# FFN first step: sum-of-squares columns moved into the spare part of the product banks, and the last tile's operand sums handed over in smaller parts

A Trainium2 kernel in raw Bass, reviewed for correctness before it was run.

## The reference

~~~python
import jax, jax.numpy as jnp
from jax import lax
import numpy as np
D_MODEL = 1024
BATCH = 1
SEQ = 1024
DEPTH = 2
DEC_BATCH = 8
DEC_SEQ = 1
PAST_LEN = 2048
PAGE_SIZE = 128
N_MIXERS = 2
N_ATTN_LAYERS = (DEPTH + 1) // 2
N_CONV_LAYERS = DEPTH // 2
N_HEADS = 16
HEAD_DIM = D_MODEL // N_HEADS
CONV_WIDTH = 3
D_FF = -(-8 * D_MODEL // (3 * 256)) * 256
Q_BLOCK = 128
RMS_EPS = 1e-6
FORGET_BIAS_INIT = 3.0
NEG_INF = -1e30
kernel_name = "fox_shortconv_hybrid_step"
def rmsnorm(x, g):
    xf = x.astype(jnp.float32)
    y = xf * lax.rsqrt(jnp.mean(xf * xf, axis=-1, keepdims=True) + RMS_EPS)
    return (y * g.astype(jnp.float32)).astype(x.dtype)
def swiglu(x, w_in, w_out):
    g, u = jnp.split(x @ w_in, 2, axis=-1)
    return (jax.nn.silu(g) * u) @ w_out
def fox_project(h, w_qkvf, b_f):
    B, T, _ = h.shape
    proj = h @ w_qkvf
    q, k, v, f = jnp.split(proj, [D_MODEL, 2 * D_MODEL, 3 * D_MODEL], axis=-1)
    q = q.reshape(B, T, N_HEADS, HEAD_DIM)
    k = k.reshape(B, T, N_HEADS, HEAD_DIM)
    v = v.reshape(B, T, N_HEADS, HEAD_DIM)
    logf = jax.nn.log_sigmoid((f + b_f).astype(jnp.float32))
    return q, k, v, logf
def fox_attend(q, cum_q, q_pos, k, v, cum_kT, k_pos):
    s = jnp.einsum('bqhd,bkhd->bhqk', q, k).astype(jnp.float32) * (HEAD_DIM ** -0.5)
    s = s + jnp.transpose(cum_q, (0, 2, 1))[..., None] - cum_kT[:, :, None, :]
    mask = k_pos[None, :] <= q_pos[:, None]
    s = jnp.where(mask[None, None], s, NEG_INF)
    p = jax.nn.softmax(s, axis=-1)
    return jnp.einsum('bhqk,bkhd->bqhd', p.astype(v.dtype), v)
def fox_prompt(q, k, v, logf):
    B, S, H, Dh = q.shape
    cum = jnp.cumsum(logf, axis=1)
    cum_kT = jnp.transpose(cum, (0, 2, 1))
    nb = S // Q_BLOCK
    qb = jnp.transpose(q.reshape(B, nb, Q_BLOCK, H, Dh), (1, 0, 2, 3, 4))
    cb = jnp.transpose(cum.reshape(B, nb, Q_BLOCK, H), (1, 0, 2, 3))
    starts = jnp.arange(nb, dtype=jnp.int32) * Q_BLOCK
    k_pos = jnp.arange(S, dtype=jnp.int32)
    def block(args):
        q_i, c_i, s0 = args
        q_pos = s0 + jnp.arange(Q_BLOCK, dtype=jnp.int32)
        return fox_attend(q_i, c_i, q_pos, k, v, cum_kT, k_pos)
    o = lax.map(block, (qb, cb, starts))
    return jnp.transpose(o, (1, 0, 2, 3, 4)).reshape(B, S, H * Dh)
def fox_sample(q, k, v, logf, ck, cv, clogf, page_table):
    DB, T, H, Dh = q.shape
    n_pages = page_table.shape[1]
    past = n_pages * PAGE_SIZE
    k_past = ck[page_table].reshape(DB, past, H, Dh)
    v_past = cv[page_table].reshape(DB, past, H, Dh)
    lf_past = clogf[page_table].reshape(DB, past, H).astype(jnp.float32)
    cum_past = jnp.cumsum(lf_past, axis=1)
    cum_new = cum_past[:, -1:] + jnp.cumsum(logf, axis=1)
    k_all = jnp.concatenate([k_past, k.astype(k_past.dtype)], axis=1)
    v_all = jnp.concatenate([v_past, v.astype(v_past.dtype)], axis=1)
    cum_kT = jnp.transpose(jnp.concatenate([cum_past, cum_new], axis=1), (0, 2, 1))
    q_pos = past + jnp.arange(T, dtype=jnp.int32)
    k_pos = jnp.arange(past + T, dtype=jnp.int32)
    o = fox_attend(q, cum_new, q_pos, k_all, v_all, cum_kT, k_pos)
    return o.reshape(DB, T, H * Dh)
def short_conv_mixer(h, prev, w_in, conv_k, w_out):
    T = h.shape[1]
    b, c, u = jnp.split(h @ w_in, 3, axis=-1)
    cu = c * u
    buf = jnp.concatenate([prev.astype(cu.dtype), cu], axis=1)
    y = conv_k[0] * buf[:, 0:T]
    for j in range(1, CONV_WIDTH):
        y = y + conv_k[j] * buf[:, j:j + T]
    return (b * y) @ w_out, buf[:, -(CONV_WIDTH - 1):]
def setup_inputs(seed: int = 0) -> dict:
    key = jax.random.key(seed)
    ks = jax.random.split(key, 24)
    n_pages = PAST_LEN // PAGE_SIZE
    n_used = DEC_BATCH * n_pages
    n_pool = n_used + (n_used + 3) // 4
    f32 = jnp.float32
    nrm = lambda k, shape, scale: jax.random.normal(k, shape, f32) * scale
    page_table = jax.random.permutation(ks[6], n_pool)[:n_used].reshape(DEC_BATCH, n_pages).astype(jnp.int32)
    return {
        "x_prompt": nrm(ks[0], (BATCH, SEQ, D_MODEL), 1.0),
        "x_sample": nrm(ks[1], (DEC_BATCH, DEC_SEQ, D_MODEL), 1.0),
        "cache_k": nrm(ks[2], (N_ATTN_LAYERS, n_pool, PAGE_SIZE, N_HEADS, HEAD_DIM), 1.0),
        "cache_v": nrm(ks[3], (N_ATTN_LAYERS, n_pool, PAGE_SIZE, N_HEADS, HEAD_DIM), 1.0),
        "cache_logf": jax.nn.log_sigmoid(FORGET_BIAS_INIT + nrm(ks[4], (N_ATTN_LAYERS, n_pool, PAGE_SIZE, N_HEADS), 1.0)),
        "state_conv": nrm(ks[5], (N_CONV_LAYERS, DEC_BATCH, CONV_WIDTH - 1, D_MODEL), 1.0),
        "page_table": page_table,
        "norm_mix": 1.0 + nrm(ks[7], (DEPTH, D_MODEL), 0.02),
        "norm_ffn": 1.0 + nrm(ks[8], (DEPTH, D_MODEL), 0.02),
        "w_ffn_in": nrm(ks[9], (DEPTH, D_MODEL, 2 * D_FF), D_MODEL ** -0.5),
        "w_ffn_out": nrm(ks[10], (DEPTH, D_FF, D_MODEL), D_FF ** -0.5),
        "norm_final": 1.0 + nrm(ks[11], (D_MODEL,), 0.02),
        "attn_w_qkvf": nrm(ks[12], (N_ATTN_LAYERS, D_MODEL, 3 * D_MODEL + N_HEADS), D_MODEL ** -0.5),
        "attn_b_f": FORGET_BIAS_INIT + nrm(ks[13], (N_ATTN_LAYERS, N_HEADS), 0.1),
        "attn_w_o": nrm(ks[14], (N_ATTN_LAYERS, D_MODEL, D_MODEL), D_MODEL ** -0.5),
        "conv_w_in": nrm(ks[15], (N_CONV_LAYERS, D_MODEL, 3 * D_MODEL), D_MODEL ** -0.5),
        "conv_kernel": nrm(ks[16], (N_CONV_LAYERS, CONV_WIDTH, D_MODEL), CONV_WIDTH ** -0.5),
        "conv_w_out": nrm(ks[17], (N_CONV_LAYERS, D_MODEL, D_MODEL), D_MODEL ** -0.5),
    }
def reference(x_prompt, x_sample, cache_k, cache_v, cache_logf, state_conv, page_table,
              norm_mix, norm_ffn, w_ffn_in, w_ffn_out, norm_final,
              attn_w_qkvf, attn_b_f, attn_w_o, conv_w_in, conv_kernel, conv_w_out):
    yp, ys = x_prompt, x_sample
    kp_l, vp_l, lp_l, ks_l, vs_l, ls_l, cp_l, cs_l = [], [], [], [], [], [], [], []
    for i in range(DEPTH):
        hp = rmsnorm(yp, norm_mix[i])
        hs = rmsnorm(ys, norm_mix[i])
        li = i // N_MIXERS
        if i % N_MIXERS == 0:
            qp, kp, vp, lfp = fox_project(hp, attn_w_qkvf[li], attn_b_f[li])
            qs, ks_, vs_, lfs = fox_project(hs, attn_w_qkvf[li], attn_b_f[li])
            mp = fox_prompt(qp, kp, vp, lfp) @ attn_w_o[li]
            ms = fox_sample(qs, ks_, vs_, lfs, cache_k[li], cache_v[li], cache_logf[li], page_table) @ attn_w_o[li]
            kp_l.append(kp); vp_l.append(vp); lp_l.append(lfp)
            ks_l.append(ks_); vs_l.append(vs_); ls_l.append(lfs)
        else:
            zeros_prev = jnp.zeros((yp.shape[0], CONV_WIDTH - 1, D_MODEL), yp.dtype)
            mp, cpn = short_conv_mixer(hp, zeros_prev, conv_w_in[li], conv_kernel[li], conv_w_out[li])
            ms, csn = short_conv_mixer(hs, state_conv[li], conv_w_in[li], conv_kernel[li], conv_w_out[li])
            cp_l.append(cpn); cs_l.append(csn)
        yp = yp + mp
        ys = ys + ms
        yp = yp + swiglu(rmsnorm(yp, norm_ffn[i]), w_ffn_in[i], w_ffn_out[i])
        ys = ys + swiglu(rmsnorm(ys, norm_ffn[i]), w_ffn_in[i], w_ffn_out[i])
    y_prompt = rmsnorm(yp, norm_final)
    y_sample = rmsnorm(ys, norm_final)
    return (y_prompt, y_sample,
            jnp.stack(kp_l), jnp.stack(vp_l), jnp.stack(lp_l),
            jnp.stack(ks_l), jnp.stack(vs_l), jnp.stack(ls_l),
            jnp.stack(cp_l), jnp.stack(cs_l))
_drawn_inputs = setup_inputs
def setup_inputs(seed=0):
    import zlib
    import numpy as np
    out = dict(_drawn_inputs(seed))
    spreads = {}
    factors = {}
    for name, (base, spread) in spreads.items():
        noise = np.random.default_rng([zlib.crc32(name.encode()), seed]).standard_normal(out[name].shape)
        drawn = base * np.exp(spread * noise) if base else spread * noise
        out[name] = __import__('jax').numpy.asarray(drawn.astype(out[name].dtype))
    for name, factor in factors.items():
        out[name] = (out[name] * factor).astype(out[name].dtype)
    return out
~~~

## The kernel before

This version passed the check below.

Parts that the change does not touch are left out, as marked.

~~~python
from contextlib import ExitStack, contextmanager
import concourse.bass as bass
from concourse import mybir
F32 = mybir.dt.float32
F32R = mybir.dt.float32r
BF16 = mybir.dt.bfloat16
I32 = mybir.dt.int32
ALU = mybir.AluOpType
ACT = mybir.ActivationFunctionType
X_AXIS = mybir.AxisListType.X
P = 128
NEG_INF = -1e30
RMS_EPS = 1e-6
class Count:
    def __init__(self, semaphore, step=1):
        self.sem, self.step, self.value, self.ups = semaphore, step, 0, 0
    def up(self):
        self.value = self.value + self.step
        self.ups += 1
        return self.value
@contextmanager
def counted_loop(engine, start, end, per):
# ... lines 23 to 37 left out
):
    _, S, D = x_prompt.shape
    NSEQ = x_sample.shape[0]
    _, POOL, PAGE, H, DH = cache_k.shape
    NPG = page_table.shape[1]
    DFF = w_ffn_out.shape[1]
    T = S + NSEQ
    KT = D // P
    TT = S // P
    NB = 3
    TB = T // NB
    BANK = 512
    NPAIR = H // 2
    QS = DH ** -0.5
    NPAGES = NSEQ * NPG
    KSLOT, VSLOT = 3, 3
    HID = DFF // P
    HN, HK = T // 2, KT // 2
    COMBO = [1, 0, 3, 2, 5, 6, 4]
    PAIRBANK = [0, 1, 2, 3, 0, 2, 3]
    FIRST_HI, FIRST, STEADY = [0, 1, 3, 2, 4, 5, 6], [0, 1, 2, 3, 4, 5, 6], [0, 1, 3, 4, 2, 5, 6]
    FIRST_SUMS, STEADY_SUMS = [1, 3, 2, 5], [1, 2, 3, 5]
    PASS = [range(0, 2), range(2, 8)]
    MSEQ = [0, 4, 1, 5, 2, 6, 3, 7]
    UNITS = [(7, 0), (7, 1), (6, 0), (6, 1), (5, 0), (5, 1), (4, 0), (4, 1), (3, 0), (2, 0), (1, 0), (0, 0)]
    BLOCKS = [(3, 0), (3, 1), (3, 2), (3, 3), (2, 0), (2, 1), (2, 2), (1, 0), (1, 1), (0, 0)]
    NSLOT, NUNIT, NBLK, TURN = 15, 12, 10, 5
    FILL = [[4, 6, 6, 5, 5, 2, 2, 2, 2, 2, 2, 2, 2, 3, 3]] * 6
    FILL += [[4, 6, 6, 5, 5, 2, 2, 2, 2, 2, 2, 2, 2, 1, 1], [4, 4, 4] + [0] * 12]
    TURN_V = [2] * 7 + [3]
    BASE, PACE = 8, 14
    KEYS = [2, 2, 3, 4, 4, 5, 6, 6, 7, 8, 8, 9, 10, 10, 11, 12]
    VALS = [4, 5, 5, 6, 7, 7, 8, 8, 9, 9, 10, 11, 11, 12, 12, 13]
    FRONT_KEYS = 6
    KEY_AT = [-1] * FRONT_KEYS + [0, 0, 1, 2, 2, 3, 4, 4, 5, 6]
    KEY_AT += [BASE + PACE * (b - 1) + g for b in range(1, NSEQ) for g in KEYS]
    NPROJ = 3 * KT
    VAL_AT = [-1] * (2 * KT) + [0, 1, 2, 3, 4, 5, 6, 7]
    VAL_AT += [BASE + PACE * b + g for b in range(NSEQ) for g in VALS]
    LAST_OF = {3: 3, 2: 6, 1: 8, 0: 9}
# ... lines 78 to 92 left out
    x_spill = nc.dram_tensor("x_spill", [KT, P, T], F32, kind="Internal").ap()
    o_spill = nc.dram_tensor("o_spill", [KT, P, S], F32, kind="Internal").ap()
    q_spill = nc.dram_tensor("q_spill", [NSEQ, D], F32, kind="Internal").ap()
# ... lines 96 to 98 left out
    with ctx:
        def sb(name, shape, dt, stack=ctx):
            return stack.enter_context(nc.sbuf_tensor(name, shape, dt))
        def sem(name):
            return ctx.enter_context(nc.semaphore(name))
        PS = ctx.enter_context(nc.psum_tensor("PS", [P, 8 * BANK], F32))
        def group(s):
            return PS[:, 3 * s * BANK:3 * (s + 1) * BANK].rearrange("p (b n) -> p b n", b=NB)[:, :, 0:TB]
        def bank(n, a=0, b=BANK):
            return PS[:, n * BANK + a:n * BANK + b]
        def ring(m):
            return [(NB * m + b) % 8 for b in range(NB)]
        def ring_parts(m):
            at, first = 0, ring(m)[0]
            while at < NB:
                n = min(NB - at, 8 - (first + at) % 8)
                yield at, (first + at) % 8, n
                at += n
        def blocks(ap):
            return ap.rearrange("p (b n) -> p b n", b=NB)
        RS_FIRST, RS_TAIL = 3 * BANK + 400, 5 * BANK + 400
        with ExitStack() as over:
            y_tok = sb("y_tok", [P, TT, D], F32, over)
            y_smp = sb("y_smp", [NSEQ, D], F32, over)
        with ExitStack() as alias:
            a_f32 = sb("a_f32", [P, 2 * KT * T - 2 * T], F32, alias)
            f01 = sb("f01", [P, 2 * T], F32, alias)
            sb("below_w", [P, 5 * KT * P], F32, alias)
            w5f = sb("w5f", [P, KT, P], F32, alias)
            rinv_w = sb("rinv_w", [P, T], F32R, alias)
        f0, f1 = f01[:, 0:T], f01[:, T:2 * T]
        a_all = sb("a_all", [P, 2 * KT * T], F32R)
        a_hi = a_all[:, 0:KT * T].rearrange("p (k t) -> p k t", t=T)
        a_lo = a_all[:, KT * T:2 * KT * T].rearrange("p (k t) -> p k t", t=T)
        c_hi = a_all[:, 0:7 * HK * HN].rearrange("p (k c n) -> p k c n", c=7, k=HK)
        raw = [sb(f"raw{s}", [P, KT, P], F32) for s in range(2)]
        w_hi = [sb(f"w_hi{s}", [P, KT, P], F32R) for s in range(2)]
        w_lo = [sb(f"w_lo{s}", [P, KT, P], F32R) for s in range(2)]
        rinv = sb("rinv", [P, T], F32)
        ident = sb("ident", [P, P], F32)
        ones = sb("ones", [P, P], F32)
        vecs = sb("vecs", [P, KT, 24], F32)
        o_smp = sb("o_smp", [P, KT, NSEQ], F32)
# ... lines 142 to 229 left out
        cf = c_f32[:, :, :, :].rearrange("p k c n -> p (k c n)")
        def tiles(flat, at, n):
            return flat[:, at:at + n * T].rearrange("p (k t) -> p k t", t=T)
        HEAVY = (3 * 7 + 3) * HN
# ... lines 234 to 248 left out
        wx_lo = wb[:, 4 * T + KT * P:4 * T + 2 * KT * P].rearrange("p (k n) -> p k n", n=P)
        def four(flat, at):
            return flat[:, at:at + HK * P].rearrange("p (k n) -> p k n", n=P)
        W_AT = [8 * T] + [4 * T + 2 * HK * P * c for c in range(4)]
# ... lines 253 to 259 left out
        ROWS = [TT, 7, 6, 5, 4, 0, 1, 2, 3]
        ROWBANK = [1, 0, 2, 3]
# ... lines 262 to 410 left out
        NORMS = dict(mix0=0, mix1=1, ffn0=2, ffn1=3, final=4)
        TAP = 5
        PREV = 8
        S_OUT, S_SUM, S_MAX, S_SPREAD = 0, 256, 272, 400
        HQ = H // 4
# ... lines 416 to 424 left out
        LAST = NPAIR - 1
        RAW1 = [KT, KT + HID + 1 + 3 * KT // 2 + KT]
        MM = [[w_count(3 * NPAIR - 1 - s) + KT + l * (4 * (HID - 1) + 3 * KT // 2 + KT) for s in range(2)] for l in range(2)]
        B_TILES = [KT + 1, KT + 1 + HID + 1 + KT]
# ... lines 429 to 629 left out
        def _(gp):
# ... lines 631 to 664 left out
            gp.memset(zt[:, :], 0.0)
            gp.memset(gone[:, :], 1.0).then_inc(sqa, KT)
            gp.wait_ge(cst, 7)
            gp.tensor_scalar(negd[:, :], sel_id[:, 0:NSEQ], -1.0, -NEG_INF, ALU.add, ALU.mult).then_inc(mfd, 1)
# ... lines 669 to 680 left out
            sums = Count(sqa)
            def add_squares(total, tile, first=False):
                gp.wait_ge(sqr, sq.up())
                if not first:
                    gp.wait_ge(sqa, sums.value)
                gp.tensor_tensor(total, total, tile, ALU.add).then_inc(sqa, 1)
                sums.up()
            def low_q(n):
# ... lines 689 to 712 left out
            def sample_scores(b):
# ... lines 714 to 716 left out
                bias = s_bias[:, :, b * NPG:(b + 1) * NPG].rearrange("p h g -> p g h")
                gp.tensor_tensor(z[:, 0:NPG, :], s_raw[:, :, :], bias, ALU.add).then_inc(zad, 1)
            def multiply_for(slot):
                for n in range(NPAGES):
# ... lines 721 to 772 left out
            def empty_sum(z3):
                gp.wait_ge(rs, rsc.up())
                then(gp.memset(z3, 0.0))
            def first_lows(l):
                jj = HID * l
                at = {c: n + 1 for n, c in enumerate(FIRST_HI)}
                A11, A12, A21, A22 = raw[0][:, 0:HK, :], raw[0][:, HK:KT, :], raw[1][:, 0:HK, :], raw[1][:, HK:KT, :]
                def low_(c, x=None):
                    gp.wait_ge(whs, 7 * jj + at[c])
                    hi, lo, sum_ = W(0, c)
                    gp.tensor_tensor(lo, sum_ if x is None else x, hi.bitcast(F32), ALU.subtract).then_inc(wls, 1)
                def sum_(c, a, b, op):
                    gp.tensor_tensor(W(0, c)[2], a, b, op).then_inc(wss, 1)
                low_(0, A11)
                gp.wait_ge(w_raw[1], 16 * (RAW1[l] + 1))
                gp.wait_ge(blo, B_TILES[l])
                sum_(1, A21, A22, ALU.add)
                add_squares(f0, f1)
                low_(1)
                for s in range(2):
                    gp.wait_ge(mm[s], MM[l][s])
                sum_(3, A11, A21, ALU.subtract)
                gp.wait_ge(wss, 4 * jj + 2)
                sum_(2, A22, W(0, 3)[2], ALU.subtract)
                gp.wait_ge(wss, 4 * jj + 3)
                add_squares(f0, f1)
                sum_(5, A12, W(0, 2)[2], ALU.subtract)
                gp.wait_ge(wss, 4 * jj + 4)
                low_(2)
                low_(3)
                low_(4, A12)
                low_(5)
                low_(6, A22)
            def w_lows(l, j):
                jj = HID * l + j
                at = {c: n + 1 for n, c in enumerate(STEADY)}
                sat = {c: n + 1 for n, c in enumerate(STEADY_SUMS)}
                A11, A12, A21, A22 = raw[0][:, 0:HK, :], raw[0][:, HK:KT, :], raw[1][:, 0:HK, :], raw[1][:, HK:KT, :]
                def low_(c, x=None):
                    gp.wait_ge(whs, 7 * jj + at[c])
                    hi, lo, sum_ = W(j, c)
                    gp.tensor_tensor(lo, sum_ if x is None else x, hi.bitcast(F32), ALU.subtract).then_inc(wls, 1)
                def sum_(c, a, b, op):
                    gp.wait_ge(mms, 7 * (jj - 1) + c + 1)
                    gp.tensor_tensor(W(j, c)[2], a, b, op).then_inc(wss, 1)
                low_(0, A11)
                gp.wait_ge(w_raw[1], 16 * (RAW1[l] + j + 1))
                sum_(1, A21, A22, ALU.add)
                gp.wait_ge(wss, 4 * jj + sat[1])
# ... lines 822 to 834 left out
            def inner_low(j):
                gp.wait_ge(bhi, hi_c.up())
                gp.tensor_tensor(fb_lo[:, j % 2, :], f1, fb_hi[:, j % 2, :].bitcast(F32), ALU.subtract).then_inc(blo, 1)
            def ffn_lows(l):
                first_lows(l)
# ... lines 840 to 874 left out
        def _(act):
# ... lines 876 to 897 left out
            then(act.activation(junk[:, :], xs4[:, :], ACT.Square, accum_out=rstd4[:, 0:1]))
            act.activation(rstd4[:, 1:2], rstd4[:, 0:1], ACT.Sqrt, bias=eps[:, :], scale=1.0 / D).then_inc(rsm, 1)
            sa, fe, rd = ctr(sqa, fev, rs)
            sa.value, rd.value = KT, 1
            def normed(m, x, norm, square_to):
                act.activation(a_hi[:, m, :] if isinstance(m, int) else
                               a_hi[:, bass.ds(m, 1), :].rearrange("p a t -> p (a t)"),
# ... lines 905 to 907 left out
                squares(x, square_to)
            def squares_free(late=0):
                act.wait_ge(sqa, sa.value - late)
            def squares(x, square_to):
                act.activation(square_to, x, ACT.Square).then_inc(sqr, 1)
                sa.up()
            def roots(tail=RS_TAIL):
                act.wait_ge(rs, rd.up())
                act.activation(rinv[:, S:T], PS[:, tail:tail + NSEQ], ACT.Sqrt, bias=eps[:, :],
                               scale=1.0 / D).then_inc(rq, 1)
                act.activation(rinv[:, 0:S], PS[:, 6 * BANK:8 * BANK], ACT.Sqrt, bias=eps[:, :],
                               scale=1.0 / D).then_inc(rq, 1)
            def high_q(n):
                s = w_slot(n)
# ... lines 922 to 946 left out
            act.wait_ge(sqr, TT)
            act.activation(rstd8[:, :], ssq[:, :], ACT.Sqrt, bias=eps[:, :], scale=1.0 / D).then_inc(ssd, 1)
            act.wait_ge(mm[0], 1)
            act.activation(gz[:, :], PS[0:H, 6 * BANK:8 * BANK], ACT.Copy).then_inc(gzc, 1)
            act.wait_ge(r8d, 1)
            for t in range(TT):
# ... lines 953 to 966 left out
            def exponentials(i, n):
                t, c = UNITS[n]
                a, w = unit_cols(n)
                for h in range(2):
# ... lines 971 to 973 left out
                    act.activation(probs(h, t)[:, a:a + w], bank(h, 0, w), ACT.Exp, bias=bias,
                                   accum_out=lsum[c][:, k:k + 1]).then_inc(exd, 1)
            def total(i, t):
                for h in range(2):
                    k = 2 * t + h
# ... lines 979 to 1204 left out
                    if c == 0:
                        act.wait_ge(w_raw[0], wr[0].value + 16 * max(1, 2 * j))
                    if c == 6:
                        act.wait_ge(w_raw[1], wr[1].value + 16 * (j + 1))
                    if c in sat:
                        act.wait_ge(wss, 4 * jj + sat[c])
                    if j > 0:
                        act.wait_ge(mms, 7 * (jj - 1) + c + 1)
                    x = {0: raw[0][:, 0:HK, :], 4: raw[0][:, HK:KT, :], 6: raw[1][:, HK:KT, :]}[c] if c in (0, 4, 6) \
                        else W(j, c)[2]
                    act.activation(W(j, c)[0], x, ACT.Copy).then_inc(whs, 1)
                    yield c
            def halves(i, norm):
                m, s = MSEQ[i], i % 2
                act.wait_ge(ev[s], evc[s].up())
                at = 1 if m < HK else 5
                act.activation(c_f32[:, m % HK, at:at + 2, :], x_res[:, m, :].rearrange("p (h n) -> p h n", h=2), ACT.Copy,
                               scale=vecs[:, m, NORMS[norm]:NORMS[norm] + 1]).then_inc(ahi, 1)
                squares_free()
                squares(x_res[:, m, :], f1)
            ctc = Count(ctd)
            def high_sums(i):
                m = MSEQ[i]
                act.wait_ge(ctd, ctc.up())
                c = slice(0, 2) if m < HK else slice(2, 7)
                act.activation(c_hi[:, m % HK, c, :], c_f32[:, m % HK, c, :], ACT.Copy).then_inc(chi, 1)
            def sums_pass(l, norm):
                w = w_highs(l, 0)
                for i in range(KT):
                    if i >= KT - 2:
                        next(w)
                    if i == 2 and l == 1:
                        act.wait_ge(outs, 32)
                    halves(i, norm)
                    if i + 2 < KT:
                        high(i % 2, 6)
                    if i == KT - 1:
                        next(w)
                        next(w)
                        next(w)
                    high_sums(i)
                roots(RS_FIRST)
                for _ in w:
                    pass
            pr = Count(prd)
            def inner_high(j):
                act.wait_ge(prd, pr.up())
                act.activation(fb_hi[:, j % 2, :], f1, ACT.Copy).then_inc(bhi, 1)
            def gate_silu(jj):
                act.wait_ge(iv, 8 * jj + 7)
                act.activation(f0, f0, ACT.Silu).then_inc(sil, 1)
            def ffn_highs(l, norm):
                for j in range(HID):
                    jj = HID * l + j
                    if j > 0:
                        act.wait_ge(w_raw[0], wr[0].value + 16 * (2 * (j - 1) + 3))
                        for s in range(2):
                            act.wait_ge(mm[s], done[s].value + 1 + 4 * (j - 1))
                        act.activation(w_hi[0][:, :, :], raw[0][:, :, :], ACT.Copy).then_inc(w_hid[0], 1)
                        inner_high(j - 1)
                    act.wait_ge(mms, 7 * jj + 1)
                    act.activation(two(f0[:, 0:HN]), pairbank(0), ACT.Copy).then_inc(iu, 1)
                    if j < HID - 1:
                        for c in w_highs(l, j + 1):
# ... lines 1269 to 1334 left out
        def _(pe):
            wlo = [Count(w_lod[s]) for s in range(2)]
            evd = [Count(ev[s]) for s in range(2)]
            def conv_product(s, parts=None):
                v, g = 1 - s, group(s)
                pe.wait_ge(w_lod[v], wlo[v].up())
                pe.wait_ge(ev[s], evd[s].up())
                for k in range(KT):
                    if parts:
                        pe.wait_ge(parts.sem, parts.up())
                    for n, (w, x) in enumerate(((w_hi[v], a_hi), (w_hi[v], a_lo), (w_lo[v], a_hi))):
                        for b in range(NB):
# ... lines 1347 to 1369 left out
            def gate_step(k):
                pe.wait_ge(alo, k + 1)
                for n, (w, x) in enumerate(((w_hi[0], a_hi), (w_hi[0], a_lo), (w_lo[0], a_hi))):
                    for b in range(2):
# ... lines 1374 to 1409 left out
            sq = Count(sqa)
            def sum_squares(total, tail):
                for _ in range(KT):
                    sq.up()
                pe.wait_ge(sqa, sq.value)
                pe.matmul(bank(6), ones[:, :], total[:, 0:BANK], start=True, stop=True)
                pe.matmul(bank(7), ones[:, :], total[:, BANK:S], start=True, stop=True)
                pe.matmul(PS[:, tail:tail + NSEQ], ones[:, :], total[:, S:T], start=True, stop=True)\
                  .then_inc(rs, 1)
            lo_parts = Count(alo)
            for _ in range(KT):
# ... lines 1421 to 1423 left out
            def sample_max(b):
# ... lines 1425 to 1427 left out
                else:
                    pe.wait_ge(q4d[2], 1)
                pe.transpose(PS[0:H, 7 * BANK + S_MAX:7 * BANK + S_MAX + P], zmax[:, :], ident[:, :]).then_inc(sa2, 1)
            def sample_spread(b):
                pe.wait_ge(sa3, b + 1)
# ... lines 1433 to 1463 left out
            def scores(i, n):
# ... lines 1465 to 1485 left out
                if diagonal:
                    for h in range(2):
                        pe.matmul(bank(h, t * P - a, t * P - a + P), ident_b[:, :], mask_b[:, :],
                                  start=False, stop=True).then_inc(sd, 1)
            def turn_block(i, x):
                jj, g = BLOCKS[x]
# ... lines 1492 to 1608 left out
            for n in range(2):
                ins = pe.matmul(bank(4 + n), ones[:, :], diag[:, 4 * n:4 * n + 4, :].rearrange("p t c -> p (t c)"),
                                start=True, stop=True)
            ins.then_inc(rs, 1)
            project(0, 1, 0, 3)
            proj_page(KT)
# ... lines 1615 to 1648 left out
            def out_pass(l, n, ready, fresh=False):
                for i in range(KT):
                    s, g = i % 2, group(i % 2)
                    pe.wait_ge(w_lod[s], wlo[s].up())
                    if i >= 2 or not fresh:
                        pe.wait_ge(ev[s], evd[s].up())
                    for q, m in enumerate(PASS[n]):
                        if i == 0:
                            pe.wait_ge(blo, ready[q])
                        hi, lo = bt(l, m)
                        for u, (w, x) in enumerate(((w_hi[s], hi), (w_hi[s], lo), (w_lo[s], hi))):
                            for b in range(NB):
                                ins = pe.matmul(g[:, b, :], w[:, q, :], x[:, b * TB:(b + 1) * TB],
                                                start=q == 0 and u == 0, stop=q == len(PASS[n]) - 1 and u == 2)
                    ins.then_inc(mm[s], 1)
            def next_norm(total, tail=RS_TAIL):
                pe.wait_ge(ev[1], evd[1].value + 1)
                sum_squares(total, tail)
            rqc = Count(rq)
            def first_normed():
                conv_product(0, parts=lo_parts)
                next_norm(s2)
                pe.wait_ge(rq, rqc.up())
                rqc.up()
            def turned_in(u):
                tok = slice(ROWS[u] * P, min(ROWS[u] * P + P, T))
                if u < 4:
                    pe.wait_ge(iv, 8 * (2 * HID - 1) + (2, 5, 6, 8)[u])
                else:
                    pe.wait_ge(row_dn, 2 * (u - 4) + 2)
                for m in range(KT):
                    out = row_bank(u, m // 4)[:, (m % 4) * P:(m % 4 + 1) * P]
                    pe.matmul(out, x_res[:, m, tok], ident[:, :], start=m % 4 == 0, stop=False, is_transpose=True,
                              skip_group_check=True)
            def row_steps(u, side, q, v, last=False):
                tok = slice(ROWS[u] * P, min(ROWS[u] * P + P, T))
                w_h, w_l = (w[:, 4 * side:4 * side + 4, :].rearrange("p m c -> p (m c)") for w in W_SLOT[v])
                for n, (h, w) in enumerate(((fb_hi, w_h), (fb_hi, w_l), (fb_lo, w_h))):
# ... lines 1687 to 1690 left out
            def final_product():
# ... lines 1692 to 1697 left out
                        row_steps(u, side, *K20)
                pe.wait_ge(w_lod[1], wlo[1].up())
                pe.wait_ge(blo, bl.up())
                for u in range(2):
                    for side in range(2):
                        row_steps(u, side, *K21, last=True)
                for u in range(2, TT + 1):
                    turned_in(u)
                    if u == 4:
                        pe.wait_ge(blo, bl.up())
                    for side in range(2):
                        row_steps(u, side, *K20)
                        row_steps(u, side, *K21, last=True)
            def half_steps(l, j, c, ks):
                x, out = COMBO[c], pairbank(PAIRBANK[c])
                W_hi, W_lo, _ = W(j, c)
                for k in ks:
                    if j == 0:
                        pe.wait_ge(alo, lo_parts.value + 2 * k + (1 if x < 2 else 2))
                    for n, (w, h) in enumerate(((W_hi, c_hi), (W_hi, c_lo), (W_lo, c_hi))):
                        for b in range(2):
                            ins = pe.matmul(out[:, b, :], w[:, k, :], h[:, k, x, b * (HN // 2):(b + 1) * (HN // 2)],
                                            start=k == 0 and n == 0, stop=k == HK - 1 and n == 2)
                if ks[-1] == HK - 1:
                    ins.then_inc(mms, 1)
            def first_pair(l):
                jj = HID * l
                pe.wait_ge(wls, 7 * jj + 1)
                if l == 1:
                    pe.wait_ge(iv, 8 * jj)
                pe.wait_ge(ev[0], evd[0].value + 1)
                half_steps(l, 0, 0, range(HK))
                pe.wait_ge(wls, 7 * jj + 2)
                pe.wait_ge(ev[1], evd[1].value + 1)
                half_steps(l, 0, 1, range(HK))
                next_norm(f0, RS_FIRST)
                pe.wait_ge(wls, 7 * jj + 3)
                half_steps(l, 0, 2, range(HK - 1))
                pe.wait_ge(wls, 7 * jj + 4)
                pe.wait_ge(rq, rqc.up())
                pe.wait_ge(rq, rqc.up())
                half_steps(l, 0, 3, range(HK - 1))
                half_steps(l, 0, 2, [HK - 1])
                half_steps(l, 0, 3, [HK - 1])
                for c in range(4, 7):
                    pe.wait_ge(wls, 7 * jj + c + 1)
                    freed(jj, c)
                    half_steps(l, 0, c, range(HK))
                lo_parts.value = lo_parts.value + KT
            def freed(jj, c):
                if c == 4:
                    pe.wait_ge(iu, jj + 1)
                if c == 5:
                    pe.wait_ge(iv, 8 * jj + 1)
                if c == 6:
                    pe.wait_ge(iv, 8 * jj + 4)
            def in_pair(l, j):
                jj = HID * l + j
                at = {c: n + 1 for n, c in enumerate(STEADY)}
                for c in range(7):
                    pe.wait_ge(wls, 7 * jj + at[c])
                    if c < 4:
                        pe.wait_ge(iv, 8 * jj - 8 + (5, 2, 6, 8)[c])
                    if c < 3:
                        tile = KT - 3 + c
                        pe.wait_ge(ev[tile % 2], evd[tile % 2].value + tile // 2 - HK + 2)
                    freed(jj, c)
                    half_steps(l, j, c, range(HK))
            W_SLOT = [(w_hi[0], w_lo[0]), (wx_hi, wx_lo)]
# ... lines 1767 to 1802 left out
            def last_first():
# ... lines 1804 to 1813 left out
                for m in range(2):
                    inner_steps(m, [(*K21, False, True)], range(NB - 1)).then_inc(mm[m], 1)
            def last_product(m):
                pe.wait_ge(ev[m % 2], evd[m % 2].up())
                inner_steps(m, [(*K20, True, False), (*K21, False, True)]).then_inc(mm[m % 2], 1)
            def ffn(l):
                first_pair(l)
# ... lines 1821 to 1854 left out
        def _(dve):
# ... lines 1856 to 1860 left out
            ah, rqc, rrc = ctr(ahi, rq, rr)
            def low_normed(m, x, norm):
                dve.wait_ge(ahi, ah.up())
                if isinstance(m, int):
# ... lines 1865 to 1869 left out
                dve.scalar_tensor_tensor(out=out, in0=x, scalar=g, in1=hi.bitcast(F32), op0=ALU.mult,
                                         op1=ALU.subtract).then_inc(alo, 1)
            def reciprocals():
                rqc.up()
                dve.wait_ge(rq, rqc.up())
                dve.reciprocal(rinv[:, :], rinv[:, :]).then_inc(rr, 1)
                dve.wait_ge(rr, rrc.up())
            def read_out(s, out, scale=1.0):
# ... lines 1878 to 1888 left out
            dve.tensor_copy(xsr[:, :, :].rearrange("p k b -> p (k b)"),
                            PS[:, 7 * BANK:7 * BANK + KT * NSEQ]).then_inc(xsd, 1)
            dve.wait_ge(rsm, 1)
            dve.reciprocal(rstd4[:, 0:1], rstd4[:, 1:2]).then_inc(rs4, 1)
            dve.wait_ge(vec_d, 1)
            dve.wait_ge(xsd, 1)
            dve.tensor_tensor(hs[:, :, :], xsr[:, :, :],
                              vecs[:, :, NORMS["mix0"]:NORMS["mix0"] + 1].to_broadcast([P, KT, NSEQ]), ALU.mult).then_inc(hsd, 1)
            g = NORMS["mix0"]
            lf3 = lf[:, :].rearrange("p (r h) -> p h r", h=H)
# ... lines 1899 to 1904 left out
            for m in range(KT + 1):
                if m < KT:
                    dve.wait_ge(ftr, m + 1)
                    if m >= 3:
                        dve.wait_ge(xsp[m % 3], 16 * (m // 3))
                        dve.wait_ge(alo, m - 2)
                    base = (2 + 2 * (m % 2)) * BANK
                    dve.tensor_copy(xf[m % 3][:, :], PS[:, base:base + S]).then_inc(fev, 1)
                if m > 0:
                    dve.wait_ge(fev, m)
                    dve.wait_ge(ahi, ah.up())
                    dve.scalar_tensor_tensor(out=a_lo[:, m - 1, 0:S], in0=xf[(m - 1) % 3][:, :], scalar=vecs[:, m - 1, g:g + 1],
                                             in1=a_hi[:, m - 1, 0:S].bitcast(F32), op0=ALU.mult, op1=ALU.subtract)\
                       .then_inc(alo, 1)
                if 5 <= m < KT:
                    gate_sums(2 * m - 10, 2 * m - 8)
# ... lines 1921 to 1939 left out
            dve.tensor_tensor(z3v, z3v, bf_bc[:, :].unsqueeze(1).to_broadcast([P, TT + 1, H]), ALU.add).then_inc(zzd, 1)
            dve.wait_ge(rs, 1)
            dve.tensor_copy(rinv[:, 0:S], PS[:, 4 * BANK:6 * BANK]).then_inc(rvd, 1)
            dve.wait_ge(fa, 1)
            dve.tensor_scalar(wt[:, :], et[:, :], 1.0, None, ALU.add).then_inc(wtd, 1)
# ... lines 1945 to 1993 left out
            def maxima(i, n):
# ... lines 1995 to 2001 left out
                if c == 1:
                    then(ins)
                    dve.tensor_reduce(nfin[:, 2 * t:2 * t + 2], nmax[:, t, :, :], X_AXIS, ALU.min).then_inc(mxd, 2)
            def sums(i, t):
                both = slice(2 * t, 2 * t + 2)
                if t >= 4:
                    dve.wait_ge(cma, 4 * i + 8 - t)
                else:
                    dve.wait_ge(exd, 2 * (NUNIT * i + 11 - t) + 2)
                dve.reciprocal(norm[1][:, both], (ltot if t >= 4 else lsum[0])[:, both]).then_inc(cmd, 1)
            def low_turned(i, x):
                for h in range(2):
# ... lines 2014 to 2047 left out
            dve.wait_ge(lgt, 1)
            dve.tensor_tensor_scan(cum[:, :], gone[:, :], PS[0:H, 6 * BANK:8 * BANK], 0.0, ALU.mult, ALU.add).then_inc(lgt, 1)
            dve.wait_ge(lgt, 2)
            dve.memset(bank(7), 1.0).then_inc(b7d, 1)
# ... lines 2052 to 2225 left out
            def add_out(m, s):
                dve.wait_ge(mm[s], done[s].up())
                dve.tensor_tensor(blocks(x_res[:, m, :]), group(s), blocks(x_res[:, m, :]), ALU.add).then_inc(ev[s], 1)
            def add_ring(m):
                s = m % 2
                dve.wait_ge(mm[s], done[s].up())
                x = blocks(x_res[:, m, :])
                for at, first, n in ring_parts(m):
                    src = PS[:, first * BANK:(first + n) * BANK].rearrange("p (b n) -> p b n", b=n)[:, :, 0:TB]
                    ins = dve.tensor_tensor(x[:, at:at + n, :], src, x[:, at:at + n, :], ALU.add)
                ins.then_inc(ev[s], 1)
            hic = Count(chi)
            ctc = Count(ctd)
            def half_sums(i, norm):
                m = MSEQ[i]
                k = m % HK
                dve.wait_ge(ahi, ah.up())
                def part(c):
                    return c_f32[:, k, c, :]
                if m < HK:
                    dve.tensor_tensor(part(0), part(2), part(1), ALU.subtract).then_inc(ctd, 1)
                else:
                    g = NORMS[norm]
                    then(dve.tensor_tensor(part(2), part(6), part(2), ALU.subtract))
                    then(dve.scalar_tensor_tensor(out=part(3), in0=x_res[:, k, 0:HN], scalar=vecs[:, k, g:g + 1],
                                                  in1=part(2), op0=ALU.mult, op1=ALU.add))
                    dve.tensor_tensor(part(4), part(5), part(3), ALU.subtract).then_inc(ctd, 1)
            def low_sums(i):
                m = MSEQ[i]
                c = slice(0, 2) if m < HK else slice(2, 7)
                dve.wait_ge(chi, hic.up())
                dve.tensor_tensor(c_lo[:, m % HK, c, :], c_f32[:, m % HK, c, :], c_hi[:, m % HK, c, :].bitcast(F32),
                                  ALU.subtract).then_inc(alo, 1)
            def sums_pass(norm):
                for i in range(KT):
                    add_out(MSEQ[i], i % 2)
                    if i > 0:
                        low_sums(i - 1)
                    half_sums(i, norm)
                low_sums(KT - 1)
                for s in range(2):
                    evc[s].value = done[s].value - done0[s]
            sl = Count(sil)
            prc = Count(prd)
            def inner(j):
                dve.wait_ge(iv, 8 * j + 8)
                then(dve.tensor_tensor(f1, f1, rinv[:, :], ALU.mult))
                dve.wait_ge(sil, sl.up())
                dve.tensor_tensor(f1, f1, f0, ALU.mult).then_inc(prd, 1)
                prc.up()
                bl.up()
            def inner_half(h, j):
                r = slice(h * HN, (h + 1) * HN)
                dve.tensor_tensor(f1[:, r], f1[:, r], f0[:, r], ALU.mult).then_inc(prd, 1)
                prc.up()
            def inner_half_low(h, q):
                r = slice(h * HN, (h + 1) * HN)
                dve.wait_ge(bhi, bh.value + HID + (1 if h == 0 else 0))
                dve.tensor_tensor(fb_lo[:, q, r], f1[:, r], fb_hi[:, q, r].bitcast(F32), ALU.subtract).then_inc(blo, 1)
                bl.up()
            def root_half(h):
                r = slice(h * HN, (h + 1) * HN)
                dve.reciprocal(rinv[:, r], rinv[:, r]).then_inc(rr, 1)
                rrc.up()
            def ffn(l, norm):
                g0, g1, u0, u1 = f0[:, 0:HN], f0[:, HN:T], f1[:, 0:HN], f1[:, HN:T]
                rqc.up()
                dve.wait_ge(rq, rqc.up())
                root_half(0)
                for j in range(HID):
# ... lines 2296 to 2316 left out
                    dve.wait_ge(iv, 8 * jj + 6)
                    dve.tensor_tensor(f0, f0, rinv[:, :], ALU.mult).then_inc(iv, 1)
                    if j == HID - 1:
                        then(dve.tensor_tensor(u1, u1, rinv[:, HN:T], ALU.mult))
# ... lines 2321 to 2349 left out
            for m in range(KT):
                s = m % 2
                dve.wait_ge(mm[s], done[s].up())
                dve.tensor_tensor(blocks(x_res[:, m, :]), group(s), blocks(x_old[:, m, :]), ALU.add).then_inc(ev[s], 1)
                if m == 1:
                    for n in range(2):
# ... lines 2356 to 2400 left out
_INS = ["x_prompt", "x_sample", "cache_k", "cache_v", "cache_logf", "state_conv", "page_table",
        "norm_mix", "norm_ffn", "w_ffn_in", "w_ffn_out", "norm_final",
        "attn_w_qkvf", "attn_b_f", "attn_w_o", "conv_w_in", "conv_kernel", "conv_w_out"]
def kernel(**inputs):
# ... lines 2405 to 2409 left out
    for name in _INS:
        a = _np.ascontiguousarray(inputs[name])
        arrays[f"in_{name}"] = a
        args.append(nc.dram_tensor(f"in_{name}", a.shape, mybir.dt.from_np(a.dtype), kind="ExternalInput").ap())
# ... lines 2414 to 2419 left out
    for i, shape in enumerate(outs):
        args.append(nc.dram_tensor(f"out_{i}", shape, F32, kind="ExternalOutput").ap())
# ... lines 2422 to 2425 left out
~~~

## The change

The first Winograd-style products of each FFN used to stall on the RMS roots, because the sum of squares took all of PSUM banks 6 and 7. The change puts that sum in columns that the pair products leave empty in banks 3 to 7, and runs it after the fourth product. The wait for the roots then moves from the fourth product to the sixth. For the last residual tile, the high and low halves of the operand sums are released in three parts, so the tensor engine can begin before all five are ready.

~~~diff
--- before.py
+++ after.py
@@ -115,9 +115,11 @@
                 yield at, (first + at) % 8, n
                 at += n
         def blocks(ap):
             return ap.rearrange("p (b n) -> p b n", b=NB)
-        RS_FIRST, RS_TAIL = 3 * BANK + 400, 5 * BANK + 400
+        RS_TAIL = 5 * BANK + 400
+        SPARE, NSPARE = HN // 2, BANK - HN // 2
+        RS_AT, RS_FULL = 3, T // (BANK - HN // 2)
         with ExitStack() as over:
             y_tok = sb("y_tok", [P, TT, D], F32, over)
             y_smp = sb("y_smp", [NSEQ, D], F32, over)
         with ExitStack() as alias:
@@ -794,13 +796,13 @@
                 sum_(3, A11, A21, ALU.subtract)
                 gp.wait_ge(wss, 4 * jj + 2)
                 sum_(2, A22, W(0, 3)[2], ALU.subtract)
                 gp.wait_ge(wss, 4 * jj + 3)
-                add_squares(f0, f1)
                 sum_(5, A12, W(0, 2)[2], ALU.subtract)
                 gp.wait_ge(wss, 4 * jj + 4)
                 low_(2)
                 low_(3)
+                add_squares(f0, f1)
                 low_(4, A12)
                 low_(5)
                 low_(6, A22)
             def w_lows(l, j):
@@ -1219,16 +1221,28 @@
                 act.wait_ge(ev[s], evc[s].up())
                 at = 1 if m < HK else 5
                 act.activation(c_f32[:, m % HK, at:at + 2, :], x_res[:, m, :].rearrange("p (h n) -> p h n", h=2), ACT.Copy,
                                scale=vecs[:, m, NORMS[norm]:NORMS[norm] + 1]).then_inc(ahi, 1)
+                if i == KT - 1:
+                    act.activation(c_hi[:, m % HK, at:at + 2, :], x_res[:, m, :].rearrange("p (h n) -> p h n", h=2), ACT.Copy,
+                                   scale=vecs[:, m, NORMS[norm]:NORMS[norm] + 1]).then_inc(chi, 1)
                 squares_free()
                 squares(x_res[:, m, :], f1)
             ctc = Count(ctd)
             def high_sums(i):
                 m = MSEQ[i]
-                act.wait_ge(ctd, ctc.up())
-                c = slice(0, 2) if m < HK else slice(2, 7)
-                act.activation(c_hi[:, m % HK, c, :], c_f32[:, m % HK, c, :], ACT.Copy).then_inc(chi, 1)
+                parts = [slice(0, 2)] if m < HK else [slice(2, 7)] if i < KT - 1 else [slice(2, 4), slice(4, 5)]
+                for c in parts:
+                    act.wait_ge(ctd, ctc.up())
+                    act.activation(c_hi[:, m % HK, c, :], c_f32[:, m % HK, c, :], ACT.Copy).then_inc(chi, 1)
+            def first_roots():
+                act.wait_ge(rs, rd.up())
+                n = NSPARE * RS_FULL
+                spare = PS[:, RS_AT * BANK:(RS_AT + RS_FULL) * BANK].rearrange("p (b n) -> p b n", n=BANK)[:, :, SPARE:BANK]
+                act.activation(rinv[:, 0:n].rearrange("p (b n) -> p b n", n=NSPARE), spare, ACT.Sqrt, bias=eps[:, :],
+                               scale=1.0 / D).then_inc(rq, 1)
+                act.activation(rinv[:, n:T], bank(RS_AT + RS_FULL, SPARE, SPARE + T - n), ACT.Sqrt, bias=eps[:, :],
+                               scale=1.0 / D).then_inc(rq, 1)
             def sums_pass(l, norm):
                 w = w_highs(l, 0)
                 for i in range(KT):
                     if i >= KT - 2:
@@ -1242,9 +1256,9 @@
                         next(w)
                         next(w)
                         next(w)
                     high_sums(i)
-                roots(RS_FIRST)
+                first_roots()
                 for _ in w:
                     pass
             pr = Count(prd)
             def inner_high(j):
@@ -1663,8 +1677,17 @@
                     ins.then_inc(mm[s], 1)
             def next_norm(total, tail=RS_TAIL):
                 pe.wait_ge(ev[1], evd[1].value + 1)
                 sum_squares(total, tail)
+            def first_norm(total):
+                for _ in range(KT):
+                    sq.up()
+                pe.wait_ge(sqa, sq.value)
+                for b in range(RS_FULL + 1):
+                    n = min(NSPARE, T - NSPARE * b)
+                    ins = pe.matmul(bank(RS_AT + b, SPARE, SPARE + n), ones[:, :], total[:, NSPARE * b:NSPARE * b + n],
+                                    start=True, stop=True)
+                ins.then_inc(rs, 1)
             rqc = Count(rq)
             def first_normed():
                 conv_product(0, parts=lo_parts)
                 next_norm(s2)
@@ -1712,9 +1735,10 @@
                 x, out = COMBO[c], pairbank(PAIRBANK[c])
                 W_hi, W_lo, _ = W(j, c)
                 for k in ks:
                     if j == 0:
-                        pe.wait_ge(alo, lo_parts.value + 2 * k + (1 if x < 2 else 2))
+                        late = {5: 1, 6: 1, 4: 2}.get(x, 0) if k == HK - 1 else 0
+                        pe.wait_ge(alo, lo_parts.value + 2 * k + (1 if x < 2 else 2) + late)
                     for n, (w, h) in enumerate(((W_hi, c_hi), (W_hi, c_lo), (W_lo, c_hi))):
                         for b in range(2):
                             ins = pe.matmul(out[:, b, :], w[:, k, :], h[:, k, x, b * (HN // 2):(b + 1) * (HN // 2)],
                                             start=k == 0 and n == 0, stop=k == HK - 1 and n == 2)
@@ -1729,22 +1753,23 @@
                 half_steps(l, 0, 0, range(HK))
                 pe.wait_ge(wls, 7 * jj + 2)
                 pe.wait_ge(ev[1], evd[1].value + 1)
                 half_steps(l, 0, 1, range(HK))
-                next_norm(f0, RS_FIRST)
                 pe.wait_ge(wls, 7 * jj + 3)
                 half_steps(l, 0, 2, range(HK - 1))
                 pe.wait_ge(wls, 7 * jj + 4)
-                pe.wait_ge(rq, rqc.up())
-                pe.wait_ge(rq, rqc.up())
                 half_steps(l, 0, 3, range(HK - 1))
                 half_steps(l, 0, 2, [HK - 1])
                 half_steps(l, 0, 3, [HK - 1])
+                first_norm(f0)
                 for c in range(4, 7):
                     pe.wait_ge(wls, 7 * jj + c + 1)
                     freed(jj, c)
+                    if c == 5:
+                        pe.wait_ge(rq, rqc.up())
+                        pe.wait_ge(rq, rqc.up())
                     half_steps(l, 0, c, range(HK))
-                lo_parts.value = lo_parts.value + KT
+                lo_parts.value = lo_parts.value + KT + 2
             def freed(jj, c):
                 if c == 4:
                     pe.wait_ge(iu, jj + 1)
                 if c == 5:
@@ -2243,20 +2268,36 @@
                 def part(c):
                     return c_f32[:, k, c, :]
                 if m < HK:
                     dve.tensor_tensor(part(0), part(2), part(1), ALU.subtract).then_inc(ctd, 1)
+                    ctc.up()
                 else:
                     g = NORMS[norm]
                     then(dve.tensor_tensor(part(2), part(6), part(2), ALU.subtract))
-                    then(dve.scalar_tensor_tensor(out=part(3), in0=x_res[:, k, 0:HN], scalar=vecs[:, k, g:g + 1],
-                                                  in1=part(2), op0=ALU.mult, op1=ALU.add))
+                    sum3 = dve.scalar_tensor_tensor(out=part(3), in0=x_res[:, k, 0:HN], scalar=vecs[:, k, g:g + 1],
+                                                    in1=part(2), op0=ALU.mult, op1=ALU.add)
+                    if i < KT - 1:
+                        then(sum3)
+                    else:
+                        sum3.then_inc(ctd, 1)
+                        dve.wait_ge(ctd, ctc.up())
                     dve.tensor_tensor(part(4), part(5), part(3), ALU.subtract).then_inc(ctd, 1)
+                    ctc.up()
+            def low_part(k, c):
+                dve.tensor_tensor(c_lo[:, k, c, :], c_f32[:, k, c, :], c_hi[:, k, c, :].bitcast(F32),
+                                  ALU.subtract).then_inc(alo, 1)
             def low_sums(i):
                 m = MSEQ[i]
-                c = slice(0, 2) if m < HK else slice(2, 7)
                 dve.wait_ge(chi, hic.up())
-                dve.tensor_tensor(c_lo[:, m % HK, c, :], c_f32[:, m % HK, c, :], c_hi[:, m % HK, c, :].bitcast(F32),
-                                  ALU.subtract).then_inc(alo, 1)
+                if i < KT - 1:
+                    low_part(m % HK, slice(0, 2) if m < HK else slice(2, 7))
+                else:
+                    dve.wait_ge(ctd, ctc.value)
+                    dve.wait_ge(chi, hic.up())
+                    low_part(m % HK, slice(2, 4))
+                    low_part(m % HK, slice(5, 7))
+                    dve.wait_ge(chi, hic.up())
+                    low_part(m % HK, slice(4, 5))
             def sums_pass(norm):
                 for i in range(KT):
                     add_out(MSEQ[i], i % 2)
                     if i > 0:
~~~

## The check

The check is the build for the chip, then a run in the instruction-level simulator with its race detector on. The run must end, and the outputs must be finite and agree with the reference within bounds. The ways it can end:

A. it passes
B. a data race: two accesses to the same memory (SBUF, PSUM or DRAM) that nothing orders, a PSUM bank conflict among them
C. a semaphore race: a wait that different increments can meet, or an increment or clear that is not ordered with a wait and can change what the wait sees
D. deadlock or hang: instructions wait on each other for ever, whether the build finds the cycle, the simulator stops, or the run times out
E. NaN or inf turns up in an output or on the way
F. wrong values: finite, but they differ from the reference by more than the check allows
G. a read of memory that was never written or still holds another tile's data, or an access out of bounds
H. the build refuses the kernel: no space, an operand or instruction that the hardware rules do not allow, or a check of the builder such as low-precision accumulation
I. the chip stops the program with an error

## The review, before the run

Sizes: T=1032, HN=516, HK=4, KT=8. So SPARE=258, NSPARE=254 and RS_FULL=4, with a remainder of 1032−1016=16.

**PSUM columns and banks (the largest change).** `first_norm` writes columns 258..511 of banks 3 to 6 and 258..273 of bank 7. Each product half is 258 columns wide. `pairbank` is not shown, but the `in_pair` waits fit banks 2n and 2n+1 starting at column 0. The old `RS_FIRST` at column 400 also relied on that gap. `first_roots` reads the same ranges, and its `[P,4,254]` output view matches.

**Written bits.** Each sum uses `start=True`, which clears the bits of its whole bank. Products 0 to 3 have all issued their stop before `first_norm`, so no open group loses its bits. Data already in the banks stays. The old version did the same in bank 3 after product 1.

**Bank conflicts.**
- The vector engine's last `add_out` read of banks 3 to 5 is covered by the `ev[1]` wait before product 1, so dropping that wait from `first_norm` is harmless.
- In `ffn` the vector engine starts only after both `rq` counts, hence after `first_norm` and both root reads.
- The scalar engine copies `pairbank(0)` after `first_roots`, in program order.
- While the roots read banks 3 to 7, the tensor engine can write none of them: product 4 goes to banks 0 and 1 and also waits for `iu`. Products 5 and 6 come after the two `rq` waits.

**Product 3 without the `rq` wait.** Earlier users of banks 6 and 7 are ordered by `ev[1]` and by `wls`. The latter goes back through `whs` to the scalar engine's last trip. That is later than the scalar engine's earlier uses of these banks.

**`alo`.** Trips 0 to 6 give 7 and the last gives 3, so 10 per pass, matching `KT + 2`. At k=3, x=2,3 waits for 8 (parts 2:4), x=5,6 for 9 (5:7) and x=4 for 10 (4:5). This agrees with the order of the `low_part` calls.

**`chi`.** 7+3 increments stand against 7+3 `hic.up()`. The direct write of parts 5:7 is number 8, 2:4 is 9 and 4:5 is 10.

**`ctd`.** 7+2 increments stand against 9 `ctc.up()` on each engine. The vector engine waits for 8 before it reads part 3 and for 9 before `low_part` reads part 4. Counts carry into layer 1 unchanged in form.

**Early write of `c_hi` parts 5:7.** It occupies words 13416..14447 of `a_all`. `f0` begins at 14448, so there is no overlap. The write follows `ev[s]` for the last `add_out`, hence the last `out_pass` product, so the tensor engine's reads of old tiles are over. The `c_f32` parts 5:7 are released under the same wait.

**Deadlock.** The eighth `add_squares` now follows `low_(3)`. That needs `whs` 3 and 4, which the scalar engine issues before `first_roots`. `first_norm` needs products 0 to 3 (`wls` 1 to 4) and the eighth add, and neither needs the roots. `low_(5)` needs `whs` 6, issued after the roots. Product 4 needs `iu`, also after the roots and not dependent on product 4. No cycle.

**`f0`, `f1` and `rinv`.** Overwrites come after `rs` or `rq`, which follow the sum's reads and the last add. Both root halves are complete before the reciprocals.

**Numerics.** `c_hi` is now rounded straight from the scaled residual. `c_lo` still subtracts it from the fp32 copy, so the split stays exact to the same order.

**Build.** Each matmul stays in one bank with at most 254 columns. The root read spans four banks in one activation, where the old one spanned two. Both visible uses of `RS_FIRST` were replaced.

Least trust: the unseen code, should it hold an absolute `alo` count after layer 0, another use of the vector engine's `ctc`, or a leftover `RS_FIRST`. The visible later consumer, `conv_product(0, parts=lo_parts)`, uses the corrected counter.

A 87%, B 5%, C 2%, D 2%, E 0.5%, F 1.5%, G 0.5%, H 1%, I 0.5%.

Forecast: A.

## The result

The version passed the check. It also gave the right result on a Trainium2 chip.

## An earlier try

An earlier version of this change failed with a data race:

~~~text
RaceCondition: Single-core race (core 0)
READ(c_f32) without proper synchronization with prior op WRITE(c_lo) which is DVE instruction #905, but this READ is only synchronized with DVE instructions through #904.
Prior Instruction I-31172 : DVE TensorTensor wait:S[chi]>=8 out=[dt.float32r@c_lo_set+13416:[[14448, 128], [1, 1032]]] in=[dt.float32@c_f32_set+13416:[[14448, 128], [1, 1032]], dt.float32@a_all_set+13416:[[16512, 128], [1, 1032]]] op=AluOpType.subtract  update:S[alo]++1
Current Instruction I-31176 : DVE TensorTensor out=[dt.float32@c_f32_set+12900:[[14448, 128], [1, 516]]] in=[dt.float32@c_f32_set+13416:[[14448, 128], [1, 516]], dt.float32@c_f32_set+12384:[[14448, 128], [1, 516]]] op=AluOpType.subtract  update:S[ctd]++1
~~~

From that version to this one:

~~~diff
--- before.py
+++ after.py
@@ -1730,19 +1730,19 @@
                         pe.wait_ge(blo, bl.up())
                     for side in range(2):
                         row_steps(u, side, *K20)
                         row_steps(u, side, *K21, last=True)
             def half_steps(l, j, c, ks):
                 x, out = COMBO[c], pairbank(PAIRBANK[c])
                 W_hi, W_lo, _ = W(j, c)
                 for k in ks:
                     if j == 0:
-                        late = {2: 1, 3: 1, 4: 2}.get(x, 0) if k == HK - 1 else 0
+                        late = {5: 1, 6: 1, 4: 2}.get(x, 0) if k == HK - 1 else 0
                         pe.wait_ge(alo, lo_parts.value + 2 * k + (1 if x < 2 else 2) + late)
                     for n, (w, h) in enumerate(((W_hi, c_hi), (W_hi, c_lo), (W_lo, c_hi))):
                         for b in range(2):
                             ins = pe.matmul(out[:, b, :], w[:, k, :], h[:, k, x, b * (HN // 2):(b + 1) * (HN // 2)],
                                             start=k == 0 and n == 0, stop=k == HK - 1 and n == 2)
                 if ks[-1] == HK - 1:
                     ins.then_inc(mms, 1)
             def first_pair(l):
                 jj = HID * l
@@ -2273,30 +2273,36 @@
                 else:
                     g = NORMS[norm]
                     then(dve.tensor_tensor(part(2), part(6), part(2), ALU.subtract))
                     sum3 = dve.scalar_tensor_tensor(out=part(3), in0=x_res[:, k, 0:HN], scalar=vecs[:, k, g:g + 1],
                                                     in1=part(2), op0=ALU.mult, op1=ALU.add)
                     if i < KT - 1:
                         then(sum3)
                     else:
                         sum3.then_inc(ctd, 1)
-                        low_part(k, slice(5, 7))
                         dve.wait_ge(ctd, ctc.up())
-                        low_part(k, slice(2, 4))
                     dve.tensor_tensor(part(4), part(5), part(3), ALU.subtract).then_inc(ctd, 1)
                     ctc.up()
             def low_part(k, c):
-                dve.wait_ge(chi, hic.up())
                 dve.tensor_tensor(c_lo[:, k, c, :], c_f32[:, k, c, :], c_hi[:, k, c, :].bitcast(F32),
                                   ALU.subtract).then_inc(alo, 1)
             def low_sums(i):
                 m = MSEQ[i]
-                low_part(m % HK, slice(0, 2) if m < HK else slice(2, 7) if i < KT - 1 else slice(4, 5))
+                dve.wait_ge(chi, hic.up())
+                if i < KT - 1:
+                    low_part(m % HK, slice(0, 2) if m < HK else slice(2, 7))
+                else:
+                    dve.wait_ge(ctd, ctc.value)
+                    dve.wait_ge(chi, hic.up())
+                    low_part(m % HK, slice(2, 4))
+                    low_part(m % HK, slice(5, 7))
+                    dve.wait_ge(chi, hic.up())
+                    low_part(m % HK, slice(4, 5))
             def sums_pass(norm):
                 for i in range(KT):
                     add_out(MSEQ[i], i % 2)
                     if i > 0:
                         low_sums(i - 1)
                     half_sums(i, norm)
                 low_sums(KT - 1)
                 for s in range(2):
                     evc[s].value = done[s].value - done0[s]
~~~

## Which parts matter

Each of these was run through the same check:

- the change without its part at lines 1745 to 2258 (from `half_steps(l, 0, c, range(HK))`) of the kernel before: failed with a data race ("RaceCondition: Single-core race (core 0) / READ(c_f32) without proper synchronization with prior op WRITE(c_f32) which is DVE instruction #905, but this READ is only synchronized with DVE instructions through #904. / Prior Instruction I-31168 : DVE TensorTensor wait:S[dv]>=59 out=[dt.float32@c_f32_set+12900:[[14448, 128], [1, 516]]] in=[dt.float32@c_f32_set+13416:[[14448, 128], [1, 516]], dt.float32@c_f32_set+12384:[[14448, 128], [1, 516]]] op=AluOpType.subtract  update:S[ctd]++1")

## Why

The evidence says most about the last tile's operand sums, so they come first.

**In-place low halves.** The race report of the earlier try names a `READ(c_f32)` against a `WRITE(c_lo)`. Both tensors have row 14448, and the write covers 13416 and on. `c_f32` has 7·516 words per k, so k=3 starts at 10836, with part 3 at 12384, part 4 at 12900 and part 5 at 13416. The detector therefore treats `c_lo` and `c_f32` as sharing memory; with equal rows, the plain reading is that each `low_part` overwrites the sums it reads.

The earlier try issued `low_part(k, slice(5, 7))` before `part(4) = part(5) - part(3)`. Part 5 then already held its own low half. A semaphore alone would have ordered the two in the wrong sense, and part 4 would have been computed from the wrong operand (not run). The cure had to be order: all low parts now follow part 4.

**The wait on `ctd`.** In this version `dve.wait_ge(ctd, ctc.value)` stands before `low_part(m % HK, slice(2, 4))`. The ninth `ctd` increment of the pass comes from part 4's subtraction, so parts 3 and 5 are overwritten only after part 4 has read them. The wait for `chi` 9 does not give this, because the scalar engine needs only `ctd` 8 (part 3) for it. Whether the check would fail without this line was not run.

**`chi`.** The direct write of `c_hi` parts 5:7 waits on no `ctd` and takes number 8. Parts 2:4 take 9 and part 4 takes 10. The run with a part left out shows why the vector engine had to change with it. The old `low_sums` waits for `chi` 8, which used to follow part 4 through `ctd`. The direct write now meets that wait too early. The report names the write at 12900, which is part 4, as not ordered before a read of `c_f32`. The reading instruction is not printed, but the old `low_sums` fits.

**`alo`.** The calls release 2:4, 5:7 and 4:5 as numbers 8, 9 and 10. At k=3, `late = {5: 1, 6: 1, 4: 2}` waits for 8, 9 and 10 to match. Keeping the earlier map `{2: 1, 3: 1, 4: 2}` with the new order would make x=2 and x=3 wait for 9, although their low halves are released as 8 (not run). `lo_parts.value + KT + 2` carries the ten increments forward. With `KT` alone, later waits would be two too low (not run).

**PSUM.** `first_norm` uses columns 258..511 of banks 3 to 6 and 258..273 of bank 7. By the Trainium skill's "PSUM — Partial Sum Buffer", a first matmul clears the written-bits of its whole bank in the quadrants it writes, so it must not fall inside an open product. It is issued after `half_steps(l, 0, 3, [HK - 1])`, when products 0 to 3 have stopped. The next product, 4, goes by `PAIRBANK` to pair 0, and it also waits for `iu`, which the scalar engine raises in `ffn_highs`, after the roots. The two `rq` waits under `if c == 5` hold back products 5 and 6.

**Liveness.** In tensor-engine order, `first_norm` comes before the `rq` waits. Had those waits stayed in front of product 3, the engine would have waited for roots whose `rs` comes later in its own program (not run).

The evidence does not test the PSUM move or the `add_squares` move apart from the rest. The listed line range also does not tell whether the inserted `rq` waits were part of what was left out.

## On a chip

The version also gave the right result on a Trainium2 chip, so the pass is not from simulation alone. By the PSUM page, engines that meet in one bank and quadrant collide whatever columns they use; here the `iu` wait before product 4 and the `rq` waits before product 5 keep the later products away from the root reads. How the chip run was repeated, or at what timing, is not shown.

## The review in hindsight

The forecast was right. What decided it was counting `chi`, `ctd` and `alo` through the last trip (10, 9 and 10) and matching 8, 9 and 10 to the order of the `low_part` calls. The PSUM column and bank count closed the other large risk.

There is one real gap. The review says the vector engine waits "for 9 before `low_part` reads part 4". That holds, but the wait also stands before the calls for 2:4 and 5:7, and its weight lies there: those calls overwrite parts 3 and 5, which part 4 reads. The review never asked whether `c_lo` is written over `c_f32`. The definition of `c_lo` is among the lines left out, so the overlap could not be read off. A hint was printed, though: the wait precedes two calls that read nothing part 4 writes, which suggests that it guards something else.

For the same reason the list of least trust names counters and leftovers, but not the order of the low parts against part 4, which is where the earlier try failed.

## What to carry to other kernels

When one release is split into several, recount the semaphore on every engine and check which event now meets each old count. In the run with a part left out, `chi` 8 no longer implied part 4. When a result may be written over its own input, list every other reader of that input and make the overwrite wait for them, on the same engine too; where the order itself is wrong, a wait only makes the wrong order certain. When a sum is moved into spare columns of a PSUM bank, check by whole bank and quadrant, both for the cleared bits and for collisions.
